# A change to a kernel

A Trainium2 kernel in raw Bass. Each change is traced through the code before it is run; then its result is given, and at the end why.

## The inputs

From the reference program:

~~~python
D_MODEL = 1024
BATCH = 1
SEQ = 512
DEPTH = 2
CHUNK = 64
MEM_LEN = 256
N_A_LAYERS = DEPTH // 2
N_B_LAYERS = DEPTH - N_A_LAYERS
MEM_HEADS = 4
MEM_HEAD_DIM = 64
MEM_W = MEM_HEADS * MEM_HEAD_DIM
MAIN_W = D_MODEL - MEM_W
CONV_W = MAIN_W
CONV_K = 3
DIFF_HEAD_DIM = 64
DIFF_HEADS = MAIN_W // (2 * DIFF_HEAD_DIM)
DIFF_QK = DIFF_HEADS * DIFF_HEAD_DIM
ROPE_DIM = DIFF_HEAD_DIM // 4
ROPE_THETA = 500000.0
D_FF = 4 * D_MODEL
Q_BLOCK = 128
EPS = 1e-6
SUBLN_EPS = 1e-5
DEPTH_2 = 1
D_MIX = D_MODEL
CONV_CH = D_MIX // 2
CONV_GROUPS = 8
CONV_WIDTH = 31
SB_HEADS = 8
SB_HEAD_DIM = 64
SB_WIDTH = SB_HEADS * SB_HEAD_DIM
D_FF_2 = int(math.ceil((8 * D_MODEL / 3) / 256) * 256)
IN_COLS = 2 * CONV_CH + 3 * SB_WIDTH
_drawn_inputs = setup_inputs
def setup_inputs(seed=0):
    out = dict(first_inputs(seed))
    for name, value in second_inputs(seed + 1).items():
        if name != "x":
            out[name + "_2"] = value
    return out
def setup_inputs(seed=0):
    import zlib
    import numpy as np
    out = dict(_drawn_inputs(seed))
    spreads = {}
    factors = {'norm_mlp': 3.811,
     'b_q_norm': 8.0,
     'b_subln': 45.368,
     'kv_norm': 5.144,
     'k_norm': 8.0,
     'mem_norm': 8.0,
     'mem_q_norm': 8.0,
     'mem_k_norm': 8.0,
     'conv_b_2': 22.424,
     'conv_ln_g_2': 117.511,
     'conv_ln_b_2': 200.0,
     'g_pre_mix_2': 8.0,
     'attn_norm_g_2': 64.0,
     'g_post_mix_2': 31.494,
     'g_pre_ffn_2': 24.734,
     'g_post_ffn_2': 34.996}
    for name, (base, spread) in spreads.items():
        noise = np.random.default_rng([zlib.crc32(name.encode()), seed]).standard_normal(out[name].shape)
        drawn = base * np.exp(spread * noise) if base else spread * noise
        out[name] = __import__('jax').numpy.asarray(drawn.astype(out[name].dtype))
    for name, factor in factors.items():
        out[name] = (out[name] * factor).astype(out[name].dtype)
    return out
~~~

## The kernel

This version passes the check below. Parts that the changes do not touch are left out, as marked.

~~~python
import itertools
import math
import numpy as np
import concourse.bass as bass
from concourse import mybir
ALU = mybir.AluOpType
ACT = mybir.ActivationFunctionType
AX = mybir.AxisListType
F32 = mybir.dt.float32
F32R = mybir.dt.float32r
BF16 = mybir.dt.bfloat16
T = 512
# ... lines 13 to 22 left out
    parts, at = [], 0
# ... lines 24 to 64 left out
    def wait_ge(self, sem, value):
        if value > self.met.get(sem.name, 0):
            self.e.wait_ge(sem, value)
            self.met[sem.name] = value
class Chunk:
    def __init__(self, first, ks, n, tiles, at):
        self.first, self.ks, self.n, self.tiles, self.at = first, ks, n, tiles, at
        self.kts = [len(k) for k in ks]
        self.last = first + len(ks) - 1
def build(nc, cols, ins, out):
    sems = {}
    def S(name):
        if name not in sems:
            sems[name] = nc.alloc_semaphore(f"s_{name}")
        return sems[name]
# ... lines 80 to 92 left out
    banks = [nc.alloc_psum_tensor(f"ps{b}", [128, 512], F32) for b in range(8)]
# ... lines 94 to 100 left out
    CON = sb([128, 2 * 128 + 64])
# ... lines 102 to 113 left out
    ONES = CON[:, 128:256]
# ... lines 115 to 117 left out
        at = [r_off if off is None else off]
# ... lines 119 to 123 left out
        take.at = at
# ... lines 125 to 130 left out
    SL, CH = {}, {}
    n_at = [0]
    def slab(parts, r0, kt, gain=None):
        src, at = [], 0
# ... lines 135 to 139 left out
    def chunk(parts, ks, tiles=4, gain=None):
# ... lines 141 to 143 left out
        c = Chunk(first, ks, sum(p[2] for p in parts), tiles, n_at[0])
        n_at[0] += tiles - 1
# ... lines 146 to 149 left out
    for l in range(2):
        CH["mem", l] = chunk([(W["w_mem_kv"][l], 0, 512)], by(2), tiles=2)
    CH["qm"] = chunk([(W["a_w_in"][0], 2304, 256)], by(4))
    for j in range(6):
        for c, c0 in enumerate((768, 1536, 0)):
            SL["gate", 3 * j + c] = slab([(W["a_w_in"][0], c0 + j * 128, 128)], 0, 8)
    for l in range(2):
# ... lines 157 to 159 left out
        else:
# ... lines 161 to 165 left out
            CH["va"] = chunk([(wkv, 768, 512)], by(2), gain="kv")
            CH["o1", 0] = chunk([(wo, 0, 512)], [[6, 7], [4, 5]])
            CH["o1", 1] = chunk([(wo, 512, 512)], [[6, 7], [4, 5], [0, 1]])
            CH["o2", 0] = chunk([(wo, 0, 512)], [[0, 1], [2, 3]])
            CH["o2", 1] = chunk([(wo, 512, 512)], [[2, 3]])
        for g in range(4):
            for m in range(8):
                SL["up", l, 8 * g + m] = slab([(W["w_up"][l], (8 * g + m) * 128, 128)], 0, 8)
# ... lines 174 to 181 stand in the diff
    for x in IN_FIRST:
        in_tile(x)
# ... lines 184 to 190 stand in the diff
    FG = (8, 8, 6)
    F0 = (0, 8, 16)
    for g, f in enumerate(FG):
        for m in range(F0[g], F0[g] + f):
            SL["gt", m] = slab([(W["w_gate_2"][0], m * 128, 128)], 0, 8)
            SL["u2", m] = slab([(W["w_up_2"][0], m * 128, 128)], 0, 8)
        w = W["w_down_2"][0][F0[g] * 128:(F0[g] + f) * 128, :]
        if g < 2:
            CH["down2", g, 0] = chunk([(w, 0, 512)], by(2, f))
        DN = [(1, j) for j in range(f // 2)] if g < 2 else [(0, 0), (0, 1), (1, 0), (1, 1), (0, 2), (1, 2)]
        for n, j in DN:
            SL["down2", g, n, j] = slab([(w, 512 * n, 512)], 256 * j, 2)
# ... lines 203 to 205 left out
    def tile_of(c, t):
        return (S("w_used"), c.last + 1) if t == c.tiles - 1 else (S("n_tile"), c.at + t + 1)
# ... lines 208 to 226 left out
    def attention_steps(slots, u0, every, after=0):
# ... lines 228 to 250 left out
    PIECES = [(c, j, t) for c in ("qb", "kb", "qa", "ka", "va", ("o1", 0), ("o1", 1), ("o2", 0))
# ... lines 252 to 257 left out
    for c, buf, at in (("qb", "QB", 13), ("kb", "KB", 29), ("qa", "QA", 45), ("ka", "KA", 61)):
# ... lines 259 to 262 left out
    for t in range(4):
# ... lines 264 to 268 left out
        PLAN_B[77 + t].append(("ev", "va", t))
# ... lines 270 to 298 left out
    for t in range(4):
        PLAN_B[85 + t].append(("add", ("o1", 0), t))
        PLAN_B[97 + t].append(("add", ("o1", 1), t))
    CV_GROUPS = [range(0, 10), range(10, 20), range(20, 31)]
    TAPS = [(j, k) for j in range(3) for k in range(31)]
    PLAN_C = []
    for n, x in enumerate(IN_FIRST):
        PLAN_C += [("tile", x), ("w", SL["in", x] + 3), ("ev", x)]
        if n < 2:
            PLAN_C += [("lo", x)]
        else:
            PLAN_C += [("taps", 2), ("lo", x), ("taps", 1 if x[0] in "qk" else 2)]
    for j in range(4):
# ... lines 312 to 319 stand in the diff
            PLAN_C += [("ev", b[1])]
        elif b[0] == "cv":
            PLAN_C += [("co", b[1])]
        PLAN_C += [("lg", u), ("taps", 2)]
# ... lines 324 to 330 stand in the diff
            PLAN_C += [("va", u - 2)]
        PLAN_C += [("sp", u)]
        if u >= 1:
            PLAN_C += [("ex", u - 1)]
# ... lines 335 to 342 stand in the diff
            PLAN_C += [("kp", u - 2)]
        PLAN_C += [BEHIND[u]]
        if u < 5:
# ... lines 346 to 358 stand in the diff
    QK = [x for x in EV if x[0] != "g"]
    GATES = [x for x in EV if x[0] == "g"]
    PAIR_NORMS = [("pair", s[1]) if s[0] == "ps" else ("ln",) for s in PLAN_C if s[0] in ("ps", "ln_var")]
    assert PAIR_NORMS == [("pair", s[1]) if s[0] == "pr" else ("ln",) for s in PLAN_C if s[0] in ("pr", "ln_rs")]
    IN_7 = [s for s in PLAN_C if s[0] in ("cv", "pt", "ln_sub", "ln_var", "ln_mul") or s[0] == "tile" and s[1] in IN_LATER]
    class Mem:
        pass
    def numbered(m, plan, heads0):
# ... lines 367 to 393 left out
    A.quad, A.after = {}, {}
    for i, a in enumerate(A.head):
        A.quad[a] = i % 2
        A.after[a] = USE[("A",) + list(A.head)[i - 2]] + 1 if i >= 2 else 0
# ... lines 398 to 476 left out
    GL = take([128, 4, T + 30])
    GLH, GLL = take([128, T + 30], F32R), take([128, T + 30], F32R)
    CV = take([128, 4, T])
    T4 = take([128, 2, T])
# ... lines 481 to 506 left out
    def in_done(x):
        return (S("glu"), GLU.index(int(x[1])) + 1) if x[0] == "v" else (S("in_ev"), EV.index(x) + 1)
    def out_of_7(step):
        kind = step[0]
        if kind == "tile":
            return in_done(step[1])
        if kind == "cv":
            return S("cv_ev"), step[1] + 1
        if kind == "pt":
            return S("pair_n"), step[1] + 1
        if kind == "ln_var":
            return S("rs_v"), USE["ln",] + 1
        return S("ln_dve"), 4 if kind == "ln_sub" else 8
    def strip_done(name, n, t):
        if t == 3:
            return S("w_used"), (SL["out", n, 3] if name == "out" else SL["down2", 2, n, 2]) + 1
# ... lines 523 to 539 left out
    def gpsimd_program(e):
# ... lines 541 to 565 left out
        def rope(buf, t):
# ... lines 567 to 584 left out
            TTT(x2, x2, tr[:, :, 0:8], ALU.add).then_inc(S("roped"), 1)
# ... lines 586 to 601 left out
    def tensor_program(e):
        q = Lane(e)
        mm = e.matmul
        at = {"slab": 0}
        def next_slab():
            i = at["slab"]
            at["slab"] += 1
            q.wait_ge(S("w_lo"), 2 * i + 2)
            return i, WH[i % N_SPLIT], WL[i % N_SPLIT]
        def mm3(ps, lh, ll, rh, rl, start, stop, skip=False):
            k = dict(skip_group_check=True) if skip else {}
            mm(ps, lh, rh, start=start, stop=False, **k)
            mm(ps, lh, rl, start=False, stop=False, **k)
            return mm(ps, ll, rh, start=False, stop=stop, **k)
        def no_step(*a):
            pass
        def tile_t(xh, xl, job, bank, free, turn=no_step, step=no_step):
            i, wh, wl = next_slab()
# ... lines 620 to 628 left out
            m.then_inc(S("w_used"), 1)
            step(1)
        def tile_n(c, xh, xl, ready, b0, free, turn=no_step, step=no_step, behind=no_step, done=0):
            n, order = c.n, [k for ks in c.ks for k in ks]
            for j, ks in enumerate(c.ks):
                if j < done:
                    continue
                i, wh, wl = next_slab()
                for t in range(c.tiles):
# ... lines 638 to 645 left out
                    if t == c.tiles - 1:
                        m.then_inc(S("w_used"), 1)
# ... lines 648 to 660 left out
        def turn_first(src, job, tiles=4):
# ... lines 662 to 664 left out
        def turn_next(src, job, k, tiles=4):
# ... lines 666 to 674 left out
        def mem_step(m, kind, *a):
# ... lines 676 to 680 left out
            if kind == "kt":
                l, pr = a
# ... lines 683 to 686 left out
            elif kind == "qt":
# ... lines 688 to 691 left out
                for pr in range(2):
                    i = e.transpose(turns[:, 128 * pr:128 * pr + 128], m.q(a[0])[:, 128 * pr:128 * pr + 128], IDENT)
                i.then_inc(S(p + "b6"), 1)
            elif kind == "s":
                u, i, pr = a[0], a[0] // 2, a[0] % 2
                q.wait_ge(S(p + "b6_lo"), m.hi["qt", i] + 1)
                if m.l == 0:
                    q.wait_ge(S(p + "b6_lo"), m.hi["kt", 0, pr] + 1)
                else:
                    q.wait_ge(S("ma_b6_lo"), A.hi["kt", 1, pr] + 1)
                q.wait_ge(S(p + "exp"), 2 * u)
                for hh in range(2):
                    r = slice(64 * hh, 64 * hh + 64)
                    mm3(banks[m.lb + hh][:, 0:256], m.QMh[r, pr, 128 * i:128 * i + 128],
                        m.QMl[r, pr, 128 * i:128 * i + 128], KMh[m.l][r, pr, :], KMl[m.l][r, pr, :], True, True).then_inc(
# ... lines 707 to 713 left out
            elif kind == "v":
                u, pr = a[0], a[0] % 2
# ... lines 716 to 720 left out
                for hh in range(2):
                    c = slice(128 * pr + 64 * hh, 128 * pr + 64 * hh + 64)
# ... lines 723 to 727 left out
            elif kind == "o":
                i_ = a[0]
                q.wait_ge(S(p + "out"), 2 * i_ + 2)
                for pr in range(2):
                    i = e.transpose(turns[:, 128 * pr:128 * pr + 128], m.OM[:, i_ % 2, 128 * pr:128 * pr + 128], IDENT)
# ... lines 733 to 808 left out
        held = []
        def piece(c, j, t, ks):
            chunk = CH[c]
            if t == 0 and ks[0] == chunk.ks[j][0]:
                held[:] = next_slab()
            _, wh, wl = held
# ... lines 815 to 832 left out
            if k == chunk.ks[j][-1]:
                if t == 3:
                    m.then_inc(S("w_used"), 1)
                elif k == chunk.ks[-1][-1]:
                    m.then_inc(S("n_tile"), 1)
        def piece_free(c, t):
# ... lines 839 to 844 left out
            elif c == "va":
# ... lines 846 to 852 left out
        def head_sums(g):
            q.wait_ge(S("sub_sq"), g + 1)
            for t in range(4):
                m = mm(banks[B.lb][:, 256 + 2 * t:258 + 2 * t], OQ1[:, 128 * t:128 * t + 128], ONES[:, 0:2], start=True,
                       stop=True)
            return m
        def unit_step(kind, *a):
# ... lines 860 to 871 left out
            elif kind == "D":
# ... lines 873 to 885 left out
                for w in range(2):
# ... lines 887 to 891 left out
                    m = mm(banks[b][:, c0 + nk - 128:c0 + nk], IDB[:, :], CHB[:, :], start=False, stop=True)
# ... lines 893 to 899 left out
            elif kind == "V":
# ... lines 901 to 905 left out
                ph, pl = PTs[w]
                for kb in range(2 * w + 2):
                    vh, vl = values_of(g, kb)
                    m = mm3(banks[B.pb][:, 256 * w:256 * w + 256], vh, vl, ph[:, kb, :], pl[:, kb, :], kb == 0,
# ... lines 910 to 942 left out
        def in_free(n):
            if n < 4:
                q.wait_ge(S("res"), RES["mlp", 1] + 28 + n + 1)
            else:
                q.wait_ge(*in_done(IN_FIRST[n - 4]))
        def v2_slab(j):
            c = CH["v2"]
            _, wh, wl = next_slab()
            for t in range(4):
# ... lines 952 to 957 left out
                if t == 3:
                    m.then_inc(S("w_used"), 1)
# ... lines 960 to 962 left out
            i = IN_7.index(step)
            if i:
                q.wait_ge(*out_of_7(IN_7[i - 1]))
            else:
                q.wait_ge(S("vz_lo"), 4)
        def logits(u):
            z, p = u % 2, u // 2 % 3
            r = slice(64 * z, 64 * z + 64)
# ... lines 971 to 977 stand in the diff
                mm3(zap(z, c), KZh[r, p, 128 * c:128 * c + 128], KZl[r, p, 128 * c:128 * c + 128],
                    QZh[r, p, QS0[c]:T], QZl[r, p, QS0[c]:T], c != 3, False, skip=True)
                m = 256 if c == 3 else 128
                i = mm(zap(z, c)[:, 0:m], IDB[:, :], STB[:, 256 - m:256], start=False, stop=False,
                       skip_group_check=True)
                if c != 2:
                    i.then_inc(S("sb_s"), 1)
        def between(u):
            z = u % 2
            for half, part in enumerate((SPh, SPl)):
# ... lines 988 to 991 left out
                for b in (3, 2, 1, 0):
                    for c in range(b, 4):
                        lhs = NTRI if c == b else NONE_
                        i = mm(zap(z, b)[:, QS0[c] - QS0[b]:], lhs[:, :], part[:, OFF[c]:OFF[c] + T - QS0[c]],
                               start=False, stop=(c == 3 and half == 1), skip_group_check=True)
            i.then_inc(S("between"), 1)
        def values(u):
# ... lines 999 to 1001 left out
            q.wait_ge(S("keep"), u)
# ... lines 1003 to 1008 left out
        def conv_group(g):
            taps = CV_GROUPS[g]
            q.wait_ge(S("cv_g"), 1)
            for k in taps:
                q.wait_ge(S("diag"), 8 if g == 2 else 6 if k >= 16 else 2 * g + 2)
                x = slice(k, k + T)
                m = mm3(banks[7][:, :], DH[:, k % 16, :], DL[:, k % 16, :], GLH[:, x], GLL[:, x], k == taps[0],
                        k == taps[-1])
            m.then_inc(S("cv_used"), 1)
        def block_step(kind, *a):
# ... lines 1019 to 1021 left out
            if kind == "tile":
                n = IN_FIRST.index(a[0]) if a[0] in IN_FIRST else -1
# ... lines 1024 to 1028 left out
            elif kind == "v2":
# ... lines 1030 to 1032 left out
            elif kind == "bt":
                between(a[0])
            elif kind == "va":
                values(a[0])
            elif kind == "cv":
# ... lines 1038 to 1040 left out
            elif kind == "ps":
                q.wait_ge(S("pair_sq"), a[0] + 1)
                q.wait_ge(S("keep"), 2 * a[0] + 2)
                for t in range(4):
                    m = mm(banks[6][:, 2 * t:2 * t + 2], OQ[:, 128 * t:128 * t + 128], HALF[:, :], start=True, stop=True)
                m.then_inc(S("pair_ps"), 1)
            elif kind == "pt":
                q.wait_ge(S("pair_b"), a[0] + 1)
# ... lines 1049 to 1068 stand in the diff
                for t in range(4):
                    m = e.transpose(banks[7][:, 128 * t:128 * t + 128], LNR[:, t:t + 1].broadcast_to([128, 128]), IDENT)
                m.then_inc(S("ln_ps"), 1)
        def mixed_ready(k):
            if k < 4:
                q.wait_ge(S("mix_lo"), k + 1)
            else:
                q.wait_ge(S("pair_lo"), k - 3)
# ... lines 1077 to 1084 left out
            return m
        def out_strip(w, j, n, t):
            return strip(w, OUT_KS[j], t, 4 * n + t, M2h, M2l, mixed_ready, j == 0, j == 3)
        def out_first(tiles):
            if not held:
                held[:] = next_slab()
            for t in tiles:
                q.wait_ge(S("sb_exp"), 21 if t < 3 else 24)
# ... lines 1093 to 1098 stand in the diff
                for i, (n, j) in enumerate(order):
                    if t == 0:
                        w.append(next_slab())
                    m = step(w[i], j, n, t)
                    if t == 3:
                        m.then_inc(S("w_used"), 1)
                    elif i > 0:
                        m.then_inc(S(done), 1)
# ... lines 1107 to 1119 stand in the diff
                q.wait_ge(S("post_v"), 8)
            turn(X, "pre_ffn", k, ts, ts[-1] == 3)
        def ffn_free(g, n):
            if n < 4 and g == 0:
                q.wait_ge(S("post_v"), 2 * n + 1)
            elif n < 4:
                q.wait_ge(S("f_ev" if g == 1 else "f_sum"), n + 1)
            else:
                q.wait_ge(S("gate2"), 2 * F0[g] + n - 3)
        for g, f in enumerate(FG):
# ... lines 1130 to 1149 left out
            for n, j in ((1, 0), (1, 1), (1, 2), (1, 3)) if g < 2 else DN[:3]:
                w = next_slab()
                for t in range(4):
                    m = down_strip(w, j, n, t)
                m.then_inc(S("w_used"), 1)
        last_strips(DN[3:], down_strip, "d_tile")
    def scalar_program(e):
        q = Lane(e)
        act = e.activation
        at = {"hi": 0}
# ... lines 1160 to 1162 left out
        def weights(to, half=0):
            for x in range(at["hi"], 2 * min(to, NSLAB) + half):
                i, h = x // 2, x % 2
                _, kt, n, gain, k0 = slabs[i]
                a = slice(h * kt * n // 2, (h + 1) * kt * n // 2)
                q.wait_ge(S(f"w_raw{i % N_RAW}"), 16 * raw_loads(i))
                q.wait_ge(S("w_used"), i - N_SPLIT + 1)
                g = col(gain, k0 + h) if gain else 1.0
                act(WH[i % N_SPLIT][:, a], RAW[i % N_RAW][:, a], ACT.Copy, scale=g).then_inc(S("w_hi"), 1)
                at["hi"] = x + 1
        def square(src, job, t):
            q.wait_ge(*x_ready(job, t))
            q.wait_ge(S("sq"), SQN[job] + t)
            act(SQ[:, :], src[:, t, :], ACT.Square, accum_out=sums(job)[:, t:t + 1]).then_inc(S("sq"), 1)
# ... lines 1177 to 1183 left out
        def turn(job, dst, gain, k, tiles=4):
            q.wait_ge(S("turn_ps"), 8 * JOB[job] + k + 1)
            q.wait_ge(S("col"), 16)
            act(dst[:, k, 0:128 * tiles], banks[4 + k % 4][:, 0:128 * tiles], ACT.Copy, scale=col(gain, k)).then_inc(
# ... lines 1188 to 1191 left out
        def mem_step(m, kind, *a):
            p, step = m.pre, (kind,) + a
            turns = banks[m.tb]
            if kind == "na":
# ... lines 1196 to 1202 left out
                act(m.scratch[m.quad[a]], src.rearrange("p (h d) -> p h d", h=4), ACT.Square).then_inc(S("head_sq"), 1)
            elif kind == "nb":
                rsqrt((m.name,) + a, 4)
            elif kind in ("kt", "qt", "t", "o"):
                q.wait_ge(S(p + "b6"), m.bank6[step] + 1)
                if kind == "kt":
                    l, pr = a
                    act(KMh[l][:, pr, :], turns[:, 0:256], ACT.Copy, scale=col(f"memk{l}")).then_inc(S(p + "b6_hi"), 1)
# ... lines 1211 to 1219 left out
            elif kind == "x":
                u, i, pr = a[0], a[0] // 2, a[0] % 2
# ... lines 1222 to 1225 left out
                for hh in range(2):
                    sc = 0.125 if m.l == 0 else RQ["QB"][:, i, 4 + 2 * pr + hh:5 + 2 * pr + hh]
# ... lines 1228 to 1269 left out
        act(RB2[:, :], banks[7][:, :], ACT.Square).then_inc(S("rb2"), 1)
        def gate_hi(j):
            q.wait_ge(S("gate"), 3 * j + 3)
            q.wait_ge(S("w_used"), CH["mem", 1].last + 1)
            act(Bh[:, j, :], G[:, j % 2, :], ACT.Copy).then_inc(S("gate_hi"), 1)
        for n in range(18):
            for s in A.plan[2 * n]:
                mem_step(A, *s)
            weights(SL["gate", n] + 3)
# ... lines 1279 to 1289 left out
        def mlp(l):
# ... lines 1291 to 1296 left out
            weights(SL["up", l, 0] + 2)
# ... lines 1298 to 1301 left out
            def h_hi(m):
                q.wait_ge(S("relu2"), 32 * l + m + 1)
                before = CH["down", l, m // 8 - 1, 1] if m >= 8 else CH["wo", 0, 1] if l == 0 else CH["o2", 1]
                q.wait_ge(S("w_used"), before.last + 1)
                act(Bh[:, m % 8, :], T2[:, m % 2, :], ACT.Copy).then_inc(S("h_hi"), 1)
            for g in range(4):
                for m in range(8 * g, 8 * g + 8):
                    i = SL["up", l, m]
# ... lines 1310 to 1312 left out
                    q.wait_ge(S("w_used"), i + 1)
# ... lines 1314 to 1327 left out
        def unit_step(kind, *a):
# ... lines 1329 to 1336 left out
            elif kind == "ev":
# ... lines 1338 to 1341 left out
                if c == "va":
                    q.wait_ge(S("w_used"), CH["va"].first + 2)
# ... lines 1344 to 1357 left out
            elif kind == "na":
# ... lines 1359 to 1362 left out
                act(HSQB[:, 0:n, :], ROWS[buf][:, t, :].rearrange("p (h d) -> p h d", h=n), ACT.Square).then_inc(
# ... lines 1364 to 1407 left out
            elif kind == "O":
# ... lines 1409 to 1414 left out
                act(OQ1[:, :], OS[:, :], ACT.Square).then_inc(S("sub_sq"), 1)
# ... lines 1416 to 1443 left out
        weights(SL["in", "g0"] + 2)
# ... lines 1445 to 1448 left out
        def block_step(kind, *a):
            if kind == "w":
                weights(a[0])
            elif kind == "ev":
                x = a[0]
                if x == "g0":
                    spread(1)
                if x[0] == "g":
                    j = GATES.index(x)
                    q.wait_ge(*in_done(x))
                    act(T4[:, j % 2, :], T4[:, j % 2, :], ACT.Sigmoid).then_inc(S("sig"), 1)
                    if j == 3:
                        e.preload_act_table_set("natural_log_exp_and_others")
            elif kind == "lo" and a[0] == "v3":
                q.wait_ge(*in_done("v3"))
                act(GLH[:, :], GL[:, 3, :], ACT.Copy).then_inc(S("cv_h"), 1)
            elif kind == "lo" and a[0] in QK:
                x = a[0]
                i, p = QK.index(x), int(x[1]) % 3
                q.wait_ge(*in_done(x))
                act((QZh if x[0] == "q" else KZh)[:, p, :], QKS[:, i % 2, :], ACT.Copy).then_inc(S("qk_hi"), 1)
            elif kind == "v2_out":
                for t in range(4):
                    q.wait_ge(*tile_of(CH["v2"], t))
# ... lines 1473 to 1484 left out
            elif kind == "sl":
# ... lines 1486 to 1489 left out
            elif kind == "ex":
# ... lines 1491 to 1496 left out
            elif kind == "ah":
# ... lines 1498 to 1501 left out
            elif kind == "kp":
# ... lines 1503 to 1505 left out
                q.wait_ge(S("pair_n"), u // 2 - 1)
                act(OSs[u // 2 % 2][r, :], banks[6][r, :], ACT.Copy).then_inc(S("keep"), 1)
                if u % 2:
                    q.wait_ge(S("keep"), u + 1)
                    q.wait_ge(S("pair_ps"), u // 2)
                    act(OQ, OSs[u // 2 % 2][:, :], ACT.Square).then_inc(S("pair_sq"), 1)
            elif kind == "co" and a[0] == 0:
                q.wait_ge(S("cv_used"), 1)
# ... lines 1514 to 1519 stand in the diff
                    ACT.Copy).then_inc(S("pair_b"), 1)
            elif kind == "pl":
                p = a[0]
# ... lines 1523 to 1541 stand in the diff
                    e.preload_act_table_set("natural_log_exp_and_others")
        for step in PLAN_C:
            block_step(*step)
        def f_square(c, n, t, src):
            q.wait_ge(S("f_sq"), 8 * c + 2 * t + n)
            act(SQ[:, 0:512], src, ACT.Square, accum_out=FS[:, 2 * t + n:2 * t + n + 1]).then_inc(S("f_sq"), 1)
        for i in range(6):
            weights(SL["out", 0, 0] + i + 3)
        q.wait_ge(S("pair_lo"), 4)
# ... lines 1551 to 1555 left out
        weights(SL["gt", 0] + 1)
# ... lines 1557 to 1562 left out
        weights(SL["gt", 0] + 2)
# ... lines 1564 to 1566 left out
        def h2_hi(g, m):
            q.wait_ge(S("gate2"), 2 * m + 2)
            q.wait_ge(S("w_used"), SL["gt", F0[g]])
            act(Bh[:, m - F0[g], :], T6[:, m % 2, :], ACT.Copy).then_inc(S("h2_hi"), 1)
        for g, f in enumerate(FG):
            for m in range(F0[g], F0[g] + f):
                weights(SL["gt", m] + 3)
# ... lines 1574 to 1578 left out
                act(T5[:, m % 2, :], T5[:, m % 2, :], ACT.Silu).then_inc(S("silu"), 1)
                weights(SL["u2", m] + 3)
# ... lines 1581 to 1604 left out
    def vector_program(e):
        q = Lane(e)
        tt, ts, stt = e.tensor_tensor, e.tensor_scalar, e.scalar_tensor_tensor
        at = {"lo": 0}
        def weights(to, half=0):
            for x in range(at["lo"], 2 * min(to, NSLAB) + half):
                i, h = x // 2, x % 2
                _, kt, n, gain, k0 = slabs[i]
# ... lines 1613 to 1615 left out
                if gain:
                    stt(lo, raw, col(gain, k0 + h), hi, ALU.mult, ALU.subtract).then_inc(S("w_lo"), 1)
# ... lines 1618 to 1620 left out
        def rsqrt_a(use, src, n, scale, eps):
            u = USE[use]
            q.wait_ge(S("rs_n"), 3 * (u - 4) + 3)
            ts(SM[:, u % 4, 0:n], src, scale, eps, ALU.mult, ALU.add).then_inc(S("rs_v"), 1)
        def rsqrt_b(use, dst, n):
# ... lines 1626 to 1632 left out
            stt(dst, r, 1.5, g, ALU.add, ALU.mult).then_inc(S("rs_n"), 1)
# ... lines 1634 to 1637 left out
        def turn(job, hi, lo, gain, k, tiles=4):
            q.wait_ge(S("turn_hi"), 8 * JOB[job] + k + 1)
            n = 128 * tiles
            stt(lo[:, k, 0:n], banks[4 + k % 4][:, 0:n], col(gain, k), hi[:, k, 0:n].bitcast(F32), ALU.mult,
                ALU.subtract).then_inc(S("turn_lo"), 1)
        def mem_step(m, kind, *a):
            p, step = m.pre, (kind,) + a
            turns = banks[m.tb]
            if kind in ("na", "nb"):
# ... lines 1647 to 1649 left out
                if kind == "na":
                    q.wait_ge(S("head_sq"), h + 1)
                    e.tensor_reduce(st[:, 4:8], m.scratch[z], AX.X, ALU.add).then_inc(S("head_sum"), 1)
# ... lines 1653 to 1659 left out
            elif kind in ("kt", "qt", "t", "o"):
                q.wait_ge(S(p + "b6_hi"), m.hi[step] + 1)
                if kind == "kt":
                    l, pr = a
                    stt(KMl[l][:, pr, :], turns[:, 0:256], col(f"memk{l}"), KMh[l][:, pr, :].bitcast(F32), ALU.mult,
# ... lines 1665 to 1675 left out
            elif kind == "s":
                u, i, pr = a[0], a[0] // 2, a[0] % 2
# ... lines 1678 to 1685 left out
                else:
                    q.wait_ge(S("rs_n"), 3 * USE["B", "QB", i] + 3)
                    stt(M[:, 2:4], M[:, 0:2], -1.0, RQ["QB"][:, i, 4 + 2 * pr:6 + 2 * pr], ALU.mult, ALU.mult).then_inc(
# ... lines 1689 to 1694 left out
            elif kind == "v":
                u, i, pr = a[0], a[0] // 2, a[0] % 2
# ... lines 1697 to 1701 left out
                tt(m.OM[:, i % 2, 128 * pr:128 * pr + 128].rearrange("p (h d) -> p h d", h=2),
                   banks[m.pb][:, 128 * pr:128 * pr + 128].rearrange("p (h d) -> p h d", h=2),
# ... lines 1704 to 1750 left out
        for n in range(18):
# ... lines 1752 to 1754 left out
            weights(SL["gate", n] + 3)
            ps = banks[n % 4][:, :]
            q.wait_ge(S("w_used"), SL["gate", n] + 1)
            q.wait_ge(S("spread"), 1)
            if c == 0:
                q.wait_ge(S("rb2"), 1)
                q.wait_ge(S("gate"), 3 * j - 4)
                tt(U1[:, z, :], ps, RB2[:, :], ALU.mult).then_inc(S("gate"), 1)
            elif c == 1:
                q.wait_ge(S("gate"), 3 * j + 1)
                q.wait_ge(S("conv3"), 4 * (j - 1))
                tt(U3[:, z, 2:T + 2], ps, U1[:, z, :], ALU.mult).then_inc(S("gate"), 1)
            else:
# ... lines 1768 to 1772 left out
                tt(G[:, z, :], ps, Y[:, z, :], ALU.mult).then_inc(S("gate"), 1)
# ... lines 1774 to 1777 left out
            if c == 1:
# ... lines 1779 to 1781 left out
                for k in (1, 2):
                    q.wait_ge(S("conv3"), 4 * j + k)
                    stt(Y[:, z, :], U3[:, z, k:k + T], col("conv3", 6 * k + j), Y[:, z, :], ALU.mult, ALU.add).then_inc(
# ... lines 1785 to 1789 left out
        def into_residual(c, n, base, job, behind=None):
            for j in range(len(c.kts)):
                weights(c.first + j + 3)
            for t in range(4):
                x = X[:, t, 512 * n:512 * n + 512]
                ps = banks[(4, 0)[n] + t][:, :]
                q.wait_ge(*tile_of(c, t))
                q.wait_ge(S("res"), base + 4 * n + t - 7)
                if job is None:
                    tt(x, ps, x, ALU.add).then_inc(S("res"), 1)
                else:
                    q.wait_ge(S("rms2"), int(job[-1]) + 1)
                    stt(x, ps, rms2(job, t, 1), x, ALU.mult, ALU.add).then_inc(S("res"), 1)
# ... lines 1803 to 1808 left out
        def mlp(l, behind=None):
# ... lines 1810 to 1813 left out
            weights(SL["up", l, 0] + 2)
# ... lines 1815 to 1820 left out
            for g in range(4):
                for m in range(8 * g, 8 * g + 8):
                    weights(SL["up", l, m] + 3)
# ... lines 1824 to 1845 left out
        for k in range(2):
# ... lines 1847 to 1849 left out
            e.tensor_reduce(LAM[:, 256 + k:257 + k], LAM[:, a], AX.X, ALU.add).then_inc(S("lam_s"), 1)
        def unit_step(kind, *a):
# ... lines 1852 to 1858 left out
            elif kind == "ev":
                c, t = a
                if c in ("kb", "va"):
                    q.wait_ge(S("v_hi"), (4 if c == "va" else 0) + t + 1)
# ... lines 1863 to 1865 left out
                elif c == "qb" and t == 3:
# ... lines 1867 to 1869 left out
                    ts(LAM[:, 261:262], LAM[:, 260:261], LAM_INIT, -1.0, ALU.add, ALU.mult).then_inc(S("lam_d"), 1)
                    ts(LAM[:, 262:263], col("subln"), 1.0 - LAM_INIT, None, ALU.mult).then_inc(S("lam_d"), 1)
            elif kind == "na":
# ... lines 1873 to 1877 left out
                e.tensor_reduce(st, HSQB[:, 0:n, :], AX.X, ALU.add).then_inc(S("head_sum"), 1)
# ... lines 1879 to 1926 left out
            elif kind == "M":
# ... lines 1928 to 1930 left out
                stt(E, E, B.MX[:, u % 4, 6:7], E2[:, u % 2, 0:128 * (u % 4 + 1)], ALU.mult, ALU.add).then_inc(S("df_c"), 1)
# ... lines 1932 to 1950 left out
            elif kind == "add":
                c, t = a
                add_out(c, t)
        def add_out(c, t):
# ... lines 1955 to 1959 left out
            tt(x, banks[t if c == ("o2", 1) else 4 + t][:, :], x, ALU.add).then_inc(S("res"), 1)
        for c, ps in ((1, PTs[0]), (3, PTs[1])):
            for x in ps:
# ... lines 1963 to 1980 left out
        weights(SL["in", "g0"] + 2)
# ... lines 1982 to 1985 left out
        e.memset(GL[:, :, 0:30], 0.0).then_inc(S("edge"), 1)
# ... lines 1987 to 1990 left out
        def taps(n):
            nonlocal done
            for i in range(done, min(done + n, len(TAPS))):
                j, k = TAPS[i]
                done = i + 1
                q.wait_ge(S("glu"), GLU.index(j) + 1)
                q.wait_ge(S("tap"), i)
                if k == 0:
                    ts(CV[:, j, :], GL[:, j, 0:T], col("convw", j), col("convb", j), ALU.mult, ALU.add).then_inc(
                        S("tap"), 1)
                else:
                    stt(CV[:, j, :], GL[:, j, k:k + T], col("convw", 4 * k + j), CV[:, j, :], ALU.mult, ALU.add).then_inc(
                        S("tap"), 1)
        def tile_out(x):
            ps = banks[IN_FIRST.index(x) % 4 if x in IN_FIRST else 7][:, :]
            q.wait_ge(S("w_used"), SL["in", x] + 1)
            q.wait_ge(S("spread"), 2)
            if x[0] == "g":
# ... lines 2009 to 2011 left out
                tt(T4[:, j % 2, :], ps, RB[:, :], ALU.mult).then_inc(S("in_ev"), 1)
            elif x[0] == "v":
                j = GATES.index("g" + x[1])
                q.wait_ge(S("sig"), j + 1)
                tt(T4[:, j % 2, :], T4[:, j % 2, :], RB[:, :], ALU.mult).then_inc(S("sig_r"), 1)
                q.wait_ge(S("sig_r"), j + 1)
                q.wait_ge(S("edge"), 2)
                tt(GL[:, int(x[1]), 30:30 + T], ps, T4[:, j % 2, :], ALU.mult).then_inc(S("glu"), 1)
            else:
                i = QK.index(x)
                q.wait_ge(S("qk_lo"), i - 1)
                stt(QKS[:, i % 2, :], ps, 0.125 if x[0] == "q" else 1.0, RB[:, :], ALU.mult, ALU.mult).then_inc(
                    S("in_ev"), 1)
        def diagonals(g):
            taps = CV_GROUPS[g]
            for part in ([k for k in taps if k < 16], [k for k in taps if k >= 16]):
                if not part:
                    continue
                n, k0 = len(part), part[0] % 16
                q.wait_ge(S("w_used"), SL["in", "k3"] + 1)
# ... lines 2032 to 2036 left out
                for dst, w in ((DH, CWH[:, at].bitcast(F32)), (DL, CWL[:, at])):
                    tt(dst[:, k0:k0 + n, :], eye, w.unsqueeze(2).broadcast_to([128, n, 128]), ALU.mult).then_inc(
                        S("diag"), 1)
        def block_step(kind, *a):
            if kind == "w":
                weights(a[0])
            elif kind == "dg":
# ... lines 2044 to 2046 left out
            elif kind == "taps":
                taps(a[0])
            elif kind == "lo" and a[0] == "v3":
                q.wait_ge(S("cv_h"), 1)
                tt(GLL[:, :], GL[:, 3, :], GLH[:, :].bitcast(F32), ALU.subtract).then_inc(S("cv_g"), 1)
# ... lines 2052 to 2062 left out
            elif kind == "sp":
                u = a[0]
                q.wait_ge(S("sb_l"), u + 1)
                for b in range(3):
                    o = slice(ZOF[b], ZOF[b] + ZN[b])
                    stt(LN_[:, o], banks[3 * (u % 2) + b][:, 0:ZN[b]], 0.0, LN_[:, o], ALU.max, ALU.add).then_inc(S("sp"), 1)
            elif kind == "sl":
# ... lines 2070 to 2076 left out
            elif kind == "co" and a[0] > 0:
                q.wait_ge(S("cv_used"), a[0] + 1)
                q.wait_ge(S("cv_ev"), a[0])
                tt(CV[:, 3, :], banks[7][:, :], CV[:, 3, :], ALU.add).then_inc(S("cv_ev"), 1)
            elif kind == "ps":
                q.wait_ge(S("pair_ps"), a[0] + 1)
                rsqrt_a(("pair",) + a, banks[6][:, 0:8], 8, 1.0 / 64, EPS)
            elif kind == "pr":
                q.wait_ge(S("pair_t"), a[0])
                rsqrt_b(("pair",) + a, HST[:, 0:8], 8)
            elif kind == "pt":
                p = a[0]
                q.wait_ge(S("pair_t"), p + 1)
                q.wait_ge(S("pair_lo"), p)
                stt(TN, banks[7][:, :], col("attng", p), OSs[p % 2][:, :], ALU.mult, ALU.mult).then_inc(S("pair_n"), 1)
            elif kind == "pl":
# ... lines 2093 to 2102 stand in the diff
            elif kind == "ln_rs":
                rsqrt_b(("ln",), LNR, 4)
            elif kind == "ln_mul":
                q.wait_ge(S("ln_ps"), 3)
                for j in range(4):
                    tt(CV[:, j, :], banks[7][:, :], CV[:, j, :], ALU.mult).then_inc(S("ln_dve"), 1)
            elif kind == "ll":
                j = a[0]
                q.wait_ge(S("mix_hi"), j + 1)
                tt(M2l[:, j, :], CV[:, j, :], M2h[:, j, :].bitcast(F32), ALU.subtract).then_inc(S("mix_lo"), 1)
        for step in PLAN_C:
            block_step(*step)
        for i in range(6):
            weights(SL["out", 0, 0] + i + 3)
        def post_a(c, t):
            a = FS[:, 2 * t:2 * t + 1]
            q.wait_ge(S("f_sq"), 8 * c + 2 * t + 2)
            if c == 0:
                tt(a, a, FS[:, 2 * t + 1:2 * t + 2], ALU.add).then_inc(S("post_s"), 1)
            else:
                stt(a, a, FS[:, 2 * t + 1:2 * t + 2], rms2("pre_ffn", t, 1), ALU.add, ALU.mult).then_inc(S("post_s"), 1)
# ... lines 2124 to 2137 left out
        def post_add(c, t, h):
            o = slice(512 * h, 512 * h + 512)
            q.wait_ge(S("post_v"), 8 * c + 2 * t + h + 1)
            tt(X[:, t, o], TF[:, t, o], X[:, t, o], ALU.add).then_inc(S("post_dve"), 1)
# ... lines 2142 to 2152 left out
        weights(SL["gt", 0] + 1)
        for k in range(4):
            turn("pre_ffn", Ah, Al, "pre_ffn", k)
        weights(SL["gt", 0] + 2)
# ... lines 2157 to 2165 left out
        for g, f in enumerate(FG):
            for m in range(F0[g], F0[g] + f):
                z = m % 2
                weights(SL["gt", m] + 3)
                n = 2 * (m - F0[g])
                q.wait_ge(S("spread"), 3)
                q.wait_ge(S("w_used"), SL["gt", m] + 1)
# ... lines 2173 to 2176 left out
                weights(SL["u2", m] + 3)
                q.wait_ge(S("w_used"), SL["u2", m] + 1)
                q.wait_ge(S("silu"), m + 1)
# ... lines 2180 to 2182 left out
            if g < 2:
# ... lines 2184 to 2186 left out
                if g == 1:
                    for t in range(4):
                        q.wait_ge(*tile_of(c, t))
                        q.wait_ge(S("f_ev"), t + 1)
                        tt(F[:, t, :], banks[t][:, :], F[:, t, :], ALU.add).then_inc(S("f_sum"), 1)
# ... lines 2192 to 2195 left out
        def last_sum(t):
            q.wait_ge(*strip_done("down2", 0, t))
            q.wait_ge(S("f_sum"), t + 1)
            tt(F[:, t, :], banks[t][:, :], F[:, t, :], ALU.add).then_inc(S("f_sum"), 1)
# ... lines 2200 to 2234 left out
~~~

## The check

Each version is built for the chip and then run in the instruction-level simulator with its race detector on. The run must end, and the outputs must be finite and agree with the reference within bounds. A version can fail by a data race, a semaphore race, a deadlock, NaN or inf, wrong values, a read of memory that it has not written, or a refusal by the build. The simulator fills memory that was never written with NaN and refuses most reads of bytes that still belong to an earlier tile.

## Change 1, to the kernel above

~~~diff
--- before.py
+++ after.py
@@ -174,8 +174,8 @@
             for n in range(2):
                 CH["down", l, g, n] = chunk([(W["w_down"][l][1024 * g:1024 * g + 1024, :], 512 * n, 512)], by(2))
     w2 = W["w_in_2"][0]
-    IN_FIRST = ["g0", "v0", "g3", "v3", "g1", "v1", "g2", "v2", "q0", "k0", "q1", "k1"]
-    IN_LATER = ["q2", "k2", "q3", "k3"]
+    IN_FIRST = ["g0", "v0", "g3", "v3", "g1", "v1", "g2", "v2", "q0", "k0", "q1", "k1", "q2"]
+    IN_LATER = ["k2", "q3", "k3"]
     IN_COL = {"v": 0, "g": 512, "q": 1024, "k": 1536}
     def in_tile(x):
         SL["in", x] = slab([(w2, IN_COL[x[0]] + 128 * int(x[1]), 128)], 0, 8)
@@ -184,7 +184,7 @@
     CH["v2"] = chunk([(w2, 2048, 512)], by(2))
     for x in IN_LATER:
         in_tile(x)
-    OUT_KS = [[4, 5], [6, 7], [0, 1], [2, 3]]
+    OUT_KS = [[4, 5], [0, 1], [2, 3], [6, 7]]
     OUT = [(0, 0), (0, 1), (0, 2), (1, 0), (1, 1), (1, 2), (0, 3), (1, 3)]
     for n, j in OUT:
         SL["out", n, j] = slab([(W["w_out_2"][0], 512 * n, 512)], 128 * OUT_KS[j][0], 2)
@@ -312,8 +312,8 @@
         PLAN_C += [("v2", j), ("w", CH["v2"].first + min(j, 2) + 3)]
         if j == 3:
             PLAN_C += [("v2_out",)]
-        PLAN_C += [("taps", 3)]
-    BEHIND = [("tile", x) for x in IN_LATER] + [("cv", g) for g in range(3)] + [("ln_sub",)]
+        PLAN_C += [("taps", 5)]
+    BEHIND = [("tile", x) for x in IN_LATER] + [("cv", g) for g in range(3)] + [("ln_sub",), ("none",)]
     for u in range(8):
         b = BEHIND[u - 1] if u else ("", "")
         if b[0] == "tile":
@@ -324,7 +324,11 @@
         if u >= 4:
             PLAN_C += [("pt" if u % 2 else "ps", u // 2 - 2)]
         if BEHIND[u][0] == "cv":
-            PLAN_C += [("dg", u - 4)]
+            PLAN_C += [("dg", u - 3)]
+        if u == 6:
+            PLAN_C += [("ln_add",)]
+        if u == 7:
+            PLAN_C += [("ln_dv",)]
         if u >= 1:
             PLAN_C += [("bt", u - 1)]
         if u >= 2:
@@ -335,8 +339,11 @@
         if b[0] == "tile":
             PLAN_C += [("lo", b[1])]
         if u >= 4 and u % 2 == 0:
-            PLAN_C += [("pr", u // 2 - 2)]
-        PLAN_C += [("taps", 2), ("sl", u)]
+            PLAN_C += [("pr", u // 2 - 2), ("px", u // 2 - 2)]
+        PLAN_C += [("taps", 2)]
+        if u == 7:
+            PLAN_C += [("ln_q", 0), ("ln_q", 1)]
+        PLAN_C += [("sl", u)]
         if u >= 1:
             PLAN_C += [("ah", u - 1), ("at", u - 1)]
         if u >= 2:
@@ -346,13 +353,12 @@
             PLAN_C += [("w", CH["v2"].last + min(u, 3) + 4)]
         if u >= 4 and u % 2:
             PLAN_C += [("pl", u // 2 - 2)]
-        PLAN_C += [("taps", 1 if u < 4 else 4 if u < 6 else 100)]
-    PLAN_C += [("bt", 7), ("ps", 2), ("va", 6), ("ex", 7), ("pr", 2), ("o", (0, 1, 2)), ("ah", 7), ("at", 7), ("kp", 6),
-               ("ln_var",), ("pt", 2), ("ln_rs",), ("va", 7), ("kp", 7), ("pl", 2), ("ps", 3), ("pr", 3), ("ln_mul",),
-               ("o", (3,)), ("pt", 3), ("silu", 0), ("pl", 3)]
-    for j in range(1, 4):
-        PLAN_C += [("silu", j), ("ll", j - 1)]
-    PLAN_C += [("ll", 3)]
+        PLAN_C += [("taps", 1 if u < 3 else 3)]
+    PLAN_C += [("ln_q", 2), ("ln_q", 3), ("bt", 7), ("ps", 2), ("ln_qa",), ("o", (0,)), ("va", 6), ("ex", 7), ("ah", 7),
+               ("at", 7), ("kp", 6), ("ln_var",), ("pr", 2), ("o", (1,)), ("ln_rs",), ("px", 2), ("ln_mul",), ("va", 7),
+               ("o", (2,)), ("silu", 0), ("ll", 0), ("pt", 2), ("kp", 7), ("ps", 3), ("silu", 1), ("ll", 1), ("o", (3,)),
+               ("silu", 2), ("pl", 2), ("ll", 2), ("silu", 3), ("ll", 3), ("w", SL["out", 0, 0] + 4), ("os", 0, 1, (0, 1, 2, 3)),
+               ("pr", 3), ("px", 3), ("os", 0, 2, (0, 1)), ("pt", 3), ("pl", 3), ("os", 0, 2, (2, 3))]
     PAIR_SUMS = {4: 1, 2: 0, 6: 2}
     EV = [s[1] for s in PLAN_C if s[0] == "tile" and s[1][0] != "v"]
     GLU = [int(s[1][1]) for s in PLAN_C if s[0] == "tile" and s[1][0] == "v"]
@@ -971,7 +977,7 @@
             q.wait_ge(S("qk_lo"), 2 * (u // 2) + 2)
             q.wait_ge(S("sb_exp"), 3 * (u - 1))
             if u == 0:
-                q.wait_ge(*in_done("k1"))
+                q.wait_ge(*in_done("q2"))
             if u == 1:
                 q.wait_ge(S("vz_lo"), 4)
             for c in range(4):
@@ -1049,20 +1055,15 @@
                 for t in range(4):
                     m = e.transpose(banks[7][:, 128 * t:128 * t + 128], TN[:, 128 * t:128 * t + 128], IDENT)
                 m.then_inc(S("pair_t"), 1)
+            elif kind == "os":
+                out_slab(*a)
             elif kind == "ln_sub":
-                for j in range(4):
-                    if j == 3:
-                        q.wait_ge(S("cv_ev"), len(CV_GROUPS))
-                    else:
-                        q.wait_ge(S("tap"), 31 * j + 31)
-                    m = mm(banks[7][:, :], ONES, CV[:, j, :], start=j == 0, stop=j == 3)
-                m.then_inc(S("ln_ps"), 1)
+                q.wait_ge(S("ln_s"), 3)
+                mm(banks[7][:, :], ONES, T4[:, 0, :], start=True, stop=True).then_inc(S("ln_ps"), 1)
             elif kind == "ln_var":
+                q.wait_ge(S("ln_q"), 7)
                 for t in range(4):
-                    for j in range(4):
-                        q.wait_ge(S("ln_act"), j + 1)
-                        m = mm(banks[7][:, 2 * t:2 * t + 2], GL[:, j, 128 * t:128 * t + 128], ONES[:, 0:2], start=j == 0,
-                               stop=j == 3)
+                    m = mm(banks[7][:, 2 * t:2 * t + 2], GL[:, 0, 128 * t:128 * t + 128], ONES[:, 0:2], start=True, stop=True)
                 m.then_inc(S("ln_ps"), 1)
             elif kind == "ln_mul":
                 q.wait_ge(S("rs_n"), 3 * USE["ln",] + 3)
@@ -1093,6 +1094,16 @@
                 m = out_strip(held, 0, 0, t)
                 if t == 3:
                     m.then_inc(S("w_used"), 1)
+        def out_slab(n, j, tiles):
+            if tiles[0] == 0:
+                held[:] = next_slab()
+            for t in tiles:
+                if n == 1 and t >= 2:
+                    q.wait_ge(S("pair_n"), 4)
+                    q.wait_ge(S("keep"), 8)
+                m = out_strip(held, j, n, t)
+                if t == 3:
+                    m.then_inc(S("w_used"), 1)
         def last_strips(order, step, done):
             w = []
             for t in range(4):
@@ -1107,13 +1118,8 @@
         held.clear()
         for step in PLAN_C:
             block_step(*step)
-        q.wait_ge(S("pair_n"), 4)
-        q.wait_ge(S("keep"), 8)
-        for n, j in OUT[1:5]:
-            w = next_slab()
-            for t in range(4):
-                m = out_strip(w, j, n, t)
-            m.then_inc(S("w_used"), 1)
+        for n, j in OUT[3:5]:
+            out_slab(n, j, range(4))
         last_strips(OUT[5:], out_strip, "o_tile")
         for k, ts in ((0, (0, 1, 2)), (1, (0, 1, 2)), (2, (0, 1, 2)), (0, (3,)), (1, (3,)), (2, (3,)), (3, (0, 1, 2, 3))):
             if k == 3:
@@ -1514,6 +1520,7 @@
                 act(CV[:, 3, :], banks[7][:, :], ACT.Identity, bias=col("convb", 3)).then_inc(S("cv_ev"), 1)
             elif kind == "pr":
                 rsqrt(("pair",) + a, 8)
+            elif kind == "px":
                 q.wait_ge(S("rs_n"), 3 * USE["pair", a[0]] + 3)
                 q.wait_ge(S("pair_lo"), a[0])
                 act(TN.rearrange("p (a b) -> p a b", a=8), HST[:, 0:8].unsqueeze(2).broadcast_to([128, 8, 64]),
@@ -1523,19 +1530,13 @@
                 q.wait_ge(S("pair_n"), p + 1)
                 q.wait_ge(S("w_used"), SL["in", "k3"] + 1)
                 act(M2h[:, 4 + p, :], TN, ACT.Copy).then_inc(S("pair_hi"), 1)
-            elif kind == "ln_sub":
-                q.wait_ge(S("tap"), len(TAPS))
-                q.wait_ge(S("cv_g"), 1)
-                for j in range(4):
-                    q.wait_ge(S("ln_dve"), j + 1)
-                    act(GL[:, j, 0:T], CV[:, j, :], ACT.Square).then_inc(S("ln_act"), 1)
             elif kind == "ln_rs":
                 rsqrt(("ln",), 4)
             elif kind == "silu":
                 j = a[0]
                 q.wait_ge(S("ln_dve"), j + 5)
                 act(CV[:, j, :], CV[:, j, :], ACT.Silu, bias=col("lnb", j), scale=col("lng", j)).then_inc(S("ln_act"), 1)
-                q.wait_ge(S("ln_act"), j + 5)
+                q.wait_ge(S("ln_act"), j + 1)
                 q.wait_ge(S("cv_used"), len(CV_GROUPS))
                 act(M2h[:, j, :], CV[:, j, :], ACT.Copy).then_inc(S("mix_hi"), 1)
                 if j == 3:
@@ -2093,10 +2094,27 @@
                 p = a[0]
                 q.wait_ge(S("pair_hi"), p + 1)
                 tt(M2l[:, 4 + p, :], TN, M2h[:, 4 + p, :].bitcast(F32), ALU.subtract).then_inc(S("pair_lo"), 1)
-            elif kind == "ln_sub":
+            elif kind == "ln_add":
+                q.wait_ge(S("tap"), len(TAPS))
+                tt(T4[:, 0, :], CV[:, 0, :], CV[:, 1, :], ALU.add).then_inc(S("ln_s"), 1)
+                q.wait_ge(S("ln_s"), 1)
+                tt(T4[:, 0, :], CV[:, 2, :], T4[:, 0, :], ALU.add).then_inc(S("ln_s"), 1)
+                q.wait_ge(S("ln_s"), 2)
+                q.wait_ge(S("cv_ev"), len(CV_GROUPS))
+                tt(T4[:, 0, :], CV[:, 3, :], T4[:, 0, :], ALU.add).then_inc(S("ln_s"), 1)
+            elif kind == "ln_dv":
                 q.wait_ge(S("ln_ps"), 1)
                 for j in range(4):
                     stt(CV[:, j, :], banks[7][:, :], -1.0 / 512, CV[:, j, :], ALU.mult, ALU.add).then_inc(S("ln_dve"), 1)
+            elif kind == "ln_q":
+                j = a[0]
+                q.wait_ge(S("ln_dve"), j + 1)
+                q.wait_ge(S("cv_g"), 1)
+                tt(GL[:, j, 0:T], CV[:, j, :], CV[:, j, :], ALU.mult).then_inc(S("ln_q"), 1)
+            elif kind == "ln_qa":
+                for j in range(1, 4):
+                    q.wait_ge(S("ln_q"), j + 3)
+                    tt(GL[:, 0, 0:T], GL[:, j, 0:T], GL[:, 0, 0:T], ALU.add).then_inc(S("ln_q"), 1)
             elif kind == "ln_var":
                 q.wait_ge(S("ln_ps"), 2)
                 rsqrt_a(("ln",), banks[7][:, 0:8:2], 4, 1.0 / 512, EPS)
~~~

### Trace

1. Hunks in order.
 - IN_FIRST gains "q2" (13 entries); IN_LATER is k2, q3, k3.
 - OUT_KS becomes [4,5],[0,1],[2,3],[6,7].
 - The v2 loop issues 5 taps; BEHIND is k2, q3, k3, cv0, cv1, cv2, ln_sub, none.
 - dg becomes u-3; ln_add enters at u=6 and ln_dv at u=7.
 - "px" is split from "pr"; ln_q 0 and 1 enter at u=7; the tail of PLAN_C is rewritten with "os" and "w".
 - logits(0) waits for q2.
 - TensorE: "os" is added, ln_sub is one matmul into bank 7 from T4[:,0], and ln_var uses GL[:,0] only.
 - out_slab is added; the strips after the plan shrink to OUT[3:5].
 - ScalarE: px is added, the squares are removed, and the silu wait becomes ln_act j+1.
 - VectorE: ln_add, ln_dv, ln_q and ln_qa replace ln_sub, using T4, GL, CV and semaphores ln_s, ln_q, ln_dve.

2. Tile q2 has index 12, so it takes bank 12 % 4 = 0. in_free(12) waits for in_done(IN_FIRST[8]), which is q0, index 8, also bank 0. logits(0) writes z=0 banks and waits for in_done("q2"). EV order is unchanged, so that wait covers k1 too. This closes.

3. Does the earlier q3 overwrite slot p=0 of QZh while logits 0 or 1 read it? Tile q3 is BEHIND[1], issued after lg 1 on TensorE, where matmuls complete in program order, as the Trainium skill's tensor engine page states. The evacuation waits for `SL["in", x] + 1` on w_used, and ScalarE waits for in_ev. So the write to slot 0 follows logits 1. logits 6 waits for qk_lo 8; lo k3 stands at u=3.

4. Are enough taps issued before ln_add waits for tap 93? n=2..7 gives 6·4 = 24, n=8..12 gives 5·3 = 15, v2 gives 20, for 59. u=0..2 add 5 each (74), and u=3..5 add 7 each (95, capped at 93). All 93 precede u=6 on VectorE, so it does not wait for a tap not yet issued.

5. Diagonals: dg g at u=g+3 and cv g behind the same u, with co g at u=g+4. The increments reach 2, 6 and 8, matching the thresholds in conv_group. Tile k3 is issued at u=2, so the w_used wait in diagonals(0) at u=3 can be met. Lines 2032 to 2036 are left out.

6. Slab order: with v2.last = L, k2, q3, k3 are L+1..L+3 and OUT[0] is L+4. The "w" at u=3 goes to L+7, so OUT[0..2] are split before the tail. The new "w" splits OUT[3] after o(3) has been issued. The order OUT[0], OUT[1], OUT[2] is the order in which out_first and out_slab take slabs. The "held" pair survives pt 3 between the two halves of os(0,2). No conflict is visible.

7. LayerNorm data: ln_add increments ln_s three times, and the tensor ln_sub waits for 3. It waits for cv_ev 3, given by co 2 at the head of u=6, before ln_add. ln_q counts 4 plus 3 from ln_qa, making 7, which ln_var awaits. ln_ps takes 1, 2, 3. Silu needs ln_act j+1, since the four square increments are gone. These counts agree.

8. Who frees bank 7? IN_7 lists, in plan order: k2, q3, k3, cv0, cv1, pt0 (u=5), cv2, ln_sub (u=6), pt1 (u=7), ln_var, ln_mul, pt2, pt3. The wait is `q.wait_ge(*out_of_7(IN_7[i - 1]))`.
 - For pt0 the predecessor is cv1: cv_ev 2. VectorE's co 1 stands at the head of u=5, before pt 0. Met.
 - For cv2 the predecessor is pt0: pair_n 1, produced by VectorE's pt 0 earlier in u=5. Met.
 - For ln_sub the predecessor is cv2: cv_ev 3, co 2 at the head of u=6. Met.
 - For pt1 the predecessor is now ln_sub: `return S("ln_dve"), 4`.

9. Can ln_dve reach 4 before pt1 needs it? The only increments up to 4 are in VectorE's ln_dv. At u=7 the plan appends lg 7, taps, then `("pt" if u % 2 else "ps", u // 2 - 2)` = ("pt", 1), and only then `("ln_dv",)`. VectorE walks PLAN_C in that order. Its pt 1 begins with `q.wait_ge(S("pair_t"), p + 1)`, that is pair_t ≥ 2. pair_t's second increment is on TensorE's pt 1 transposes. TensorE's pt 1 waits for ln_dve ≥ 4. VectorE cannot pass pt 1 to issue ln_dv, so this is a cycle of two queues. The old plan had ln_sub behind u=7, after pt 1, so pt 1's predecessor was cv2.

10. Is the bank 7 wait really applied to pt? The call site lies in left-out lines (the head of the tensor block_step, lines 1019 to 1021). The printed pt branch has only the pair_b wait before its transposes. IN_7 contains pt steps with an out_of_7 entry, and nothing printed in that branch guards cv's bank 7 otherwise, so the table is evidently consulted for it. If it were not, pt 1 would transpose TN over the ln_sub sum in bank 7 before ln_dv reads it. That would be a failure as well, as wrong data, so no reading makes this order sound.

11. Remaining places. In the tail, ln_var's predecessor is pt1, ln_mul's is ln_var (rs_v), and pt2's is ln_mul (ln_dve 8). VectorE's order ln_var, ln_rs, ln_mul, pt 2 meets each. out_slab with n=1 guards banks 6 and 7 by pair_n 4 and keep 8; n=0 uses banks 0 to 3 after sb_exp 24. No second fault appears.

12. The finding of steps 8 and 9 holds on every schedule, since both queues issue in program order. TensorE should stop at pt 1 waiting for ln_dve 4, and VectorE at pt 1 waiting for pair_t 2, with the other engines starving behind them. The forecast is a deadlock at u=7.

Verdict before the run: it deadlocks (chance of passing: 3 in 100).

### Result

The version deadlocked.

~~~text
DeadlockException: Deadlock detected!
simulate(): machine quiescent with 9 timeline(s) still parked — deadlock:
  Core 0: DVE waits for PE, PE waits for DVE.
  Core 0: DVE is stuck at I-12469 (EventSemaphore, just before kernel.py:2092): s_pair_t (Sem167) is 1 and must be >= 2. PE I-7472 (Matmult, kernel.py:1056) would add 1, but comes 4 instructions after I-7468, where PE is stuck; 2 more instructions would add to it.
  Core 0: PE is stuck at I-7468 (EventSemaphore, just before kernel.py:1056): s_ln_dve (Sem171) is 0 and must be >= 4. DVE I-12472 (TensorScalarPtr, kernel.py:2108) would add 1, but comes 2 instructions after I-12469, where DVE is stuck; 7 more instructions would add to it.
  Core 0: SP is stuck at I-16719 (DMACopy, kernel.py:541): s_w_lo (Sem105) is 430 and must be >= 432. DVE I-12540 (TensorTensor, kernel.py:1620) would add 1, but comes 41 instructions after I-12469, where DVE is stuck; 141 more instructions would add to it.
  Core 0: PL is stuck at I-16252 (EventSemaphore, just before kernel.py:605): s_values (Sem159) is 5 and must be >= 8. PE I-7508 (Matmult, kernel.py:621) would add 1, but comes 37 instructions after I-7468, where PE is stuck; 2 more instructions would add to it.
  Core 0: ACT is stuck at I-15337 (Activation, kernel.py:1501): s_between (Sem156) is 6 and must be >= 7. PE I-749
~~~

## Trying a fix

Steps 8 and 9 found it: DVE is stuck at pt 1, s_pair_t 1 of 2, and PE at pt 1, s_ln_dve 0 of 4, because `("ln_dv",)` follows pt 1. The message breaks off within ACT's entry. The repair must put the four subtractions ahead of pt 1.

~~~diff
--- before.py
+++ after.py
@@ -322,4 +322,6 @@
             PLAN_C += [("co", b[1])]
         PLAN_C += [("lg", u), ("taps", 2)]
+        if u == 7:
+            PLAN_C += [("ln_dv",)]
         if u >= 4:
             PLAN_C += [("pt" if u % 2 else "ps", u // 2 - 2)]
@@ -328,6 +330,4 @@
         if u == 6:
             PLAN_C += [("ln_add",)]
-        if u == 7:
-            PLAN_C += [("ln_dv",)]
         if u >= 1:
             PLAN_C += [("bt", u - 1)]
~~~

ln_dv now needs only ln_ps 1, from the ln_sub matmul at the end of u=6, which TensorE reaches without work from VectorE's u=7. Its four increments then release bank 7 for pt 1. No count changes, and the subtractions still follow ln_add's reads through ln_s 3. The rewritten tail has not yet run, so a race or wrong order behind left-out waits is the remaining risk; a pass is more likely than not. Chance of passing: 79 in 100.

The patched version passed the check.

The pass confirms that with `ln_dv` ahead of pt 1 both queues get through u = 7, and that the rewritten tail holds in the simulator; the patched version was not run on a chip. The patch cures the fault: bank 7 is read before pair 1's transposes reuse it. It adds no wait, changes no count and keeps every part of the change. The try's sentence that the repair must put the subtractions ahead of pt 1 is too strict: issuing `ln_sub` between pt 1 and `ln_dv` would also break this cycle, since pt 1 would again follow cv2 on bank 7, but it would give up the earlier sum.

## Why change 1 failed

The deciding rule is program order on each queue against its waits: an engine cannot issue a release that stands behind its own wait for the work which needs that release. It comes from the code and the message. In the passing kernel `ln_sub` was `BEHIND[7]`, issued after pt 1. The Trainium skill's hang debugging page names unsatisfiable semaphore waits as a cause of hangs, so a chip would likely hang too (not run).

The trace in hindsight. The forecast before the first run was right, by the real cause. Step 9 decided it, with step 8 giving the new predecessor of pt 1. Step 10 rested on left-out lines for whether the bank 7 guard applies to pt. The result settles it: TensorE was parked on that guard just before the transposes. Steps 5 and 11 also lean partly on unprinted lines; the patched version supports them only as far as the simulator goes.

To carry over. When a step that shares a PSUM bank is moved in a plan that several engines walk, take the new predecessor of each later user. Then check that the engine which releases the bank issues that release before any wait of its own that needs the later user's work, directly or through another engine.
